# A change to a kernel

A Trainium2 kernel in raw Bass. Each change is traced through the code before it is run; then its result is given, and at the end why.

## The inputs

From the reference program:

~~~python
D_MODEL = 1024
BATCH = 1
SEQ = 512
DEPTH = 4
CHUNK = 64
N_MIXERS = 3
CONV_A_WIDTH = 31
CONV_C_WIDTH = 3
SGU_BLOCK = 128
SGU_HEADS = 8
SGU_WIDTH = 2 * D_MODEL
SGU_GROUP = SGU_WIDTH // SGU_HEADS
D_FF = -(-8 * D_MODEL // (3 * 256)) * 256
D_PLE = 256
ALPHA = (2 * DEPTH) ** 0.25
BETA = (8 * DEPTH) ** -0.25
LN_EPS = 1e-5
N_A = (DEPTH + 2) // 3
N_B = (DEPTH + 1) // 3
N_C = DEPTH // 3
kernel_name = "interleaved_conv_sgu_shortconv_deepnorm_trunk"
_drawn_inputs = setup_inputs
def setup_inputs(seed: int = 0) -> dict:
    key = jax.random.key(seed)
    ks = jax.random.split(key, 32)
    f32 = jnp.float32
    def nrm(k, shape, scale):
        return jax.random.normal(k, shape, f32) * scale
    D, E = D_MODEL, SGU_WIDTH
    return {
        "x": nrm(ks[0], (BATCH, SEQ, D), 1.0),
        "p": nrm(ks[1], (DEPTH, BATCH, SEQ, D_PLE), 1.0),
        "a_w_pw1": nrm(ks[2], (N_A, D, 2 * D), D ** -0.5),
        "a_b_pw1": nrm(ks[3], (N_A, 2 * D), 0.02),
        "a_w_dw": nrm(ks[4], (N_A, CONV_A_WIDTH, D), CONV_A_WIDTH ** -0.5),
        "a_b_dw": nrm(ks[5], (N_A, D), 0.02),
        "a_ln_g": 1.0 + nrm(ks[6], (N_A, D), 0.02),
        "a_ln_b": nrm(ks[7], (N_A, D), 0.02),
        "a_w_pw2": nrm(ks[8], (N_A, D, D), BETA * D ** -0.5),
        "b_w_in": nrm(ks[9], (N_B, D, 2 * E), D ** -0.5),
        "b_b_in": nrm(ks[10], (N_B, 2 * E), 0.02),
        "b_ln_g": 1.0 + nrm(ks[11], (N_B, E), 0.02),
        "b_ln_b": nrm(ks[12], (N_B, E), 0.02),
        "b_w_s": nrm(ks[13], (N_B, SGU_HEADS, SGU_BLOCK, SGU_BLOCK), SGU_BLOCK ** -0.5),
        "b_b_s": 1.0 + nrm(ks[14], (N_B, SGU_HEADS, SGU_BLOCK), 0.02),
        "b_w_out": nrm(ks[15], (N_B, E, D), BETA * E ** -0.5),
        "c_w_in": nrm(ks[16], (N_C, D, 3 * D), D ** -0.5),
        "c_w_conv": nrm(ks[17], (N_C, CONV_C_WIDTH, D), CONV_C_WIDTH ** -0.5),
        "c_w_out": nrm(ks[18], (N_C, D, D), BETA * D ** -0.5),
        "ln1_g": 1.0 + nrm(ks[19], (DEPTH, D), 0.02),
        "ln1_b": nrm(ks[20], (DEPTH, D), 0.02),
        "ln2_g": 1.0 + nrm(ks[21], (DEPTH, D), 0.02),
        "ln2_b": nrm(ks[22], (DEPTH, D), 0.02),
        "ffn_w_gate": nrm(ks[23], (DEPTH, D, D_FF), D ** -0.5),
        "ffn_w_up": nrm(ks[24], (DEPTH, D, D_FF), D ** -0.5),
        "ffn_w_down": nrm(ks[25], (DEPTH, D_FF, D), BETA * D_FF ** -0.5),
        "ple_w_gate": nrm(ks[26], (DEPTH, D, D), D ** -0.5),
        "ple_w_proj": nrm(ks[27], (DEPTH, D_PLE, D), D_PLE ** -0.5),
        "ple_norm_g": 1.0 + nrm(ks[28], (DEPTH, D), 0.02),
    }
def setup_inputs(seed=0):
    import zlib
    import numpy as np
    out = dict(_drawn_inputs(seed))
    spreads = {}
    factors = {'a_b_pw1': 8.0,
     'a_b_dw': 8.0,
     'a_ln_g': 54.896,
     'a_ln_b': 55.532,
     'b_b_in': 8.0,
     'b_ln_g': 64.0,
     'b_ln_b': 64.0,
     'b_b_s': 64.0,
     'ple_norm_g': 3.228,
     'ln1_g': 3.374,
     'ln1_b': 3.429,
     'ln2_g': 3.327,
     'ln2_b': 3.459}
    for name, (base, spread) in spreads.items():
        noise = np.random.default_rng([zlib.crc32(name.encode()), seed]).standard_normal(out[name].shape)
        drawn = base * np.exp(spread * noise) if base else spread * noise
        out[name] = __import__('jax').numpy.asarray(drawn.astype(out[name].dtype))
    for name, factor in factors.items():
        out[name] = (out[name] * factor).astype(out[name].dtype)
    return out
~~~

## The kernel

This version passes the check below. Parts that the changes do not touch are left out, as marked.

~~~python
from contextlib import ExitStack
import concourse.bass as bass
from concourse import mybir
ALU = mybir.AluOpType
ACT = mybir.ActivationFunctionType
F32 = mybir.dt.float32
F32R = mybir.dt.float32r
P = 128
BANK = 512
D_MODEL = 1024
SEQ = 512
DEPTH = 4
CHUNK = 64
X_COLS = 256
TAPS_A = 31
TAPS_C = 3
TAPS_PE = 20
SGU_BLOCK = 128
SGU_HEADS = 8
SGU_WIDTH = 2 * D_MODEL
D_FF = 2816
D_PLE = 256
ALPHA = (2 * DEPTH) ** 0.25
EPS = 1e-5
DT = D_MODEL // P
FT = D_FF // P
ET = SGU_WIDTH // P
TT = SEQ // P
PAD = TAPS_A - 1
UK = 2
RING = 6
TILES = 4
LEAD = 4
HALF = SEQ // 2
SKEW = 4
AHEAD = RING - SKEW
class Group:
    def __init__(self, stage, index, g, unit, units, mark):
        self.stage, self.index, self.g, self.unit, self.units, self.mark = stage, index, g, unit, units, mark
    def used(self, ku):
        return self.mark + ku + 1 if ku < self.units - 1 else self.end()
    def tile(self, j):
        return self.mark + self.units - 1 + j + 1
    def end(self):
        return self.mark + self.units - 1 + TILES
class Stage:
    def __init__(self, kind, layer, k_tiles):
        self.kind, self.layer, self.k_tiles = kind, layer, k_tiles
        self.groups = []
        self.src0 = self.gate0 = self.prod0 = self.norm = self.out0 = self.stats_g = None
# ... lines 51 to 80 left out
    def norm(s):
        s.norm, s.stats_g = at["norm"], at["g"]
        at["norm"] += 1
        freed[at["g"]] = ("var_ready", at["norm"])
        at["g"] += 1
        write(s)
    def norm_halves(s):
        s.norm = at["halves"]
        at["halves"] += 1
    def write(s, tiles=DT):
        s.out0 = at["x"]
        at["x"] += tiles
# ... lines 93 to 121 left out
ROWS = [("ln1_g", DEPTH), ("ln1_b", DEPTH), ("ln2_g", DEPTH), ("ln2_b", DEPTH), ("ple_norm_g", DEPTH),
# ... lines 123 to 125 left out
N_ROWS = 0
# ... lines 127 to 129 left out
ROW_TILES = -(-N_ROWS // P)
N_ROW_DMAS = sum((ROW0[_name] + _n * DT - 1) // P - ROW0[_name] // P + 1 for _name, _n in ROWS)
def trunk(nc, ins, out):
# ... lines 133 to 137 left out
    with ctx:
        base = [nc.sbuf_base]
        def sb(name, words, dt=F32):
            at = -(-base[0] // 32) * 32
            base[0] = at + 4 * words
            return nc.alloc_sbuf_tensor_at(name, [P, words], dt, offset=at), at
        def also(name, words, dt, at):
            return nc.alloc_sbuf_tensor_at(name, [P, words], dt, offset=at)
# ... lines 146 to 148 left out
        xf, _ = sb("xf", DT * SEQ)
# ... lines 150 to 155 left out
        tmp, _ = sb("tmp", 6 * SEQ)
# ... lines 157 to 162 left out
        ones, _ = sb("ones", P)
# ... lines 164 to 166 left out
        psum = ctx.enter_context(nc.psum_tensor("psum", [P, 8 * BANK], F32))
# ... lines 168 to 170 left out
        def tiles(t, m, n=1, width=SEQ):
            return t[:, m * width:(m + n) * width]
        def tile3(t, m, n, width=SEQ):
            return tiles(t, m, n, width).rearrange("p (n s) -> p n s", n=n)
        def many(ap, n):
            return ap.rearrange("p (o w) -> p o w", o=1).broadcast_to([P, n, ap.shape[1]])
        def bank(g, j, n=1):
            b = (g % 2) * TILES + j
            return psum[:, b * BANK:(b + n) * BANK]
        def banks3(g, j, n):
            return bank(g, j, n).rearrange("p (n s) -> p n s", n=n)
        def hcol(ap, h):
            return ap[:, h * HALF:(h + 1) * HALF]
        def tile3h(t, m, n, h):
            return tile3(t, m, n)[:, :, h * HALF:(h + 1) * HALF]
        def pair_bank(g, q, h):
            return bank(g, 2 * h + q).rearrange("p (n s) -> p n s", n=2)
        def pair_banks(g, q):
            return bank(g, 0, TILES).rearrange("p (h q n s) -> p h q n s", h=2, q=2, n=2)[:, :, q]
        def half_bank(s, h, i):
            return bank(s.groups[-1].g + 1 - h, 2 * h + i)
        def by_halves(t, m):
            return tiles(t, m, 2).rearrange("p (n h s) -> p h n s", n=2, h=2)
        def gate_lo(m):
            return (h_hi, DT + m) if m < 6 else (h_lo, DT + m - 6)
        def norm_lo(s, m):
            return (a_lo, m) if s.kind == "mixer_out" else gate_lo(m)
        def col(name, vec, m=0):
            c = ROW0[name] + vec * DT + m
            return prm[:, c:c + 1]
        HL = FT
        CONV_AT = 8 * SEQ
        CW = PAD + SEQ
        conv_x = h_f32[:, CONV_AT:CONV_AT + DT * CW].rearrange("p (m s) -> p m s", m=DT)
        CONV_Y = HL + 8
        PROJ, PROJ_SQ = DT, 0
        V_BIAS, ROW_SUM, B_S, W_T, W_S = HL + 10, HL + 14, HL + 16, HL + 18, HL + 20
        def u_tile(f):
            return (8 + f, h_hi, 8 + f) if f < FT - 8 else (HL + 8 + f - (FT - 8), h_lo, 8 + f - (FT - 8))
# ... lines 210 to 213 left out
        DIAG_A = 2 * DT * SEQ // (TILES * P)
        DIAG_H = CONV_AT // SEQ + -(-DT * CW // SEQ)
        assert TAPS_PE - DIAG_A <= SEQ // P and DIAG_H + TILES <= HL
        def diag(i, k):
            at = (i * DIAG_A + k) * P
            return a_f32[:, at:at + P] if k < DIAG_A else tiles(h_f32, DIAG_H + i)[:, (k - DIAG_A) * P:(k - DIAG_A + 1) * P]
        def following(s):
            return stages[stages.index(s) + 1]
        def lo_of_unit(u):
            return lo_ready, u + 1
# ... lines 224 to 227 left out
        def slot_freed(u):
            return pe_done, used[u - RING]
        def ffn_in(layer):
            return next(s for s in stages if s.kind == "ffn_in" and s.layer == layer)
        def sem(name):
            return ctx.enter_context(nc.semaphore(name))
# ... lines 234 to 236 left out
        pe_done = sem("pe_done")
# ... lines 238 to 255 left out
        z_pair = sem("z_pair")
        sq_first = sem("sq_first")
        sq_pair = sem("sq_pair")
        first_summed = sem("first_summed")
        half_sums = sem("half_sums")
        half_stats = sem("half_stats")
# ... lines 262 to 317 left out
            def __init__(self, eng, s):
                self.eng, self.s, self.n = eng, s, 0
            def add(self, ins_):
                ins_.then_inc(self.s, 1)
                self.n += 1
            def settle(self, back=0):
                if self.n > back:
                    self.eng.wait_ge(self.s, self.n - back)
# ... lines 326 to 350 left out
            def load(u, parts):
                if u >= RING:
                    sp.wait_ge(*slot_freed(u))
                dst = raw_u[u % RING].rearrange("p (a n) -> p a n", a=UK)
                for to, view in parts:
                    sp.dma_start(dst[to], view).then_inc(raw_landed[u % RING], 16)
            def parts_of(s, grp, k0):
                rows, whole = slice(k0, k0 + UK), slice(None)
                if s.kind == "ffn_in":
                    both = [ins[name][s.layer].rearrange("(a p) n -> p a n", p=P) for name in ("ffn_w_gate", "ffn_w_up")]
                    return [((whole, whole, slice(256 * i, 256 * (i + 1))),
                             view[:, rows, 256 * grp.index:256 * (grp.index + 1)]) for i, view in enumerate(both)]
                view, columns = w_src(s)
                starts = [c + step * grp.index for c, step in columns]
                if len(starts) == 2:
                    return [((whole, whole, slice(256 * i, 256 * (i + 1))), view[:, rows, c:c + 256])
                            for i, c in enumerate(starts)]
                return [((whole, i), view[:, k0 + i, starts[0]:starts[0] + BANK]) for i in range(UK)]
            def load_x(c):
                sp.dma_start(x_in.rearrange("p (t d) -> p t d", t=TT)[:, :, c * X_COLS:(c + 1) * X_COLS],
                             ins["x"][0].rearrange("(t p) d -> p t d", p=P)[:, :, c * X_COLS:(c + 1) * X_COLS])\
                  .then_inc(x_landed[c], 16)
# ... lines 373 to 413 left out
        def _(pool):
            pool.memset(ident[:, :], 0.0).then_inc(const_ready, 1)
            pool.memset(ones[:, :], 1.0 / D_MODEL).then_inc(const_ready, 1)
            pool.wait_ge(const_ready, 1)
            pool.affine_select(out=ident[:, :], in_=ident[:, :], compare_op=ALU.not_equal, fill=1.0,
                               base=0, pattern=[[-1, P]], channel_multiplier=1).then_inc(const_ready, 1)
        @block.tensor
        def _(pe):
            pe.wait_ge(const_ready, 3)
            def turn_x(m):
                pe.wait_ge(x_landed[m * P // X_COLS], 16)
                if m >= TILES:
                    pe.wait_ge(xf_ready, m - TILES + 1)
                for t in range(TT):
                    last = pe.transpose(bank(1, m % TILES)[:, t * P:(t + 1) * P],
                                        x_in[:, t * D_MODEL + m * P:t * D_MODEL + (m + 1) * P], ident[:, :])
                last.then_inc(x_t_done, 1)
            def turn_rows():
                pe.wait_ge(row_landed, 16 * N_ROW_DMAS)
                pe.wait_ge(xf_ready, DT)
                for r in range(ROW_TILES):
                    k = min(P, N_ROWS - r * P)
                    pe.transpose(psum[:, TILES * BANK + r * P:TILES * BANK + r * P + k],
                                 h_f32[0:k, CONV_Y * SEQ + r * P:CONV_Y * SEQ + (r + 1) * P],
                                 ident[0:k, 0:k]).then_inc(prm_t_done, 1)
            def take_half(g):
                if g >= 2:
                    name, count = freed[g - 2]
                    pe.wait_ge(by_name[name], count)
                elif g == 1:
                    pe.wait_ge(prm_ready, 2)
            def operands(slot, a, j, hi, lo, by_token):
                if by_token:
                    return (*(x[:, j * P:(j + 1) * P] for x in (hi, lo)),
                            *(x[slot][:, a * BANK:(a + 1) * BANK] for x in (hi_u, lo_u)))
                return (*(x[slot][:, a * BANK + j * P:a * BANK + (j + 1) * P] for x in (hi_u, lo_u)), hi, lo)
            def unit_by_k(s, grp, ku, waits):
                slot, by_token = (grp.unit + ku) % RING, s.kind == "sgu_v"
                first = grp.unit == 0
                for a in range(UK):
# ... lines 454 to 458 left out
                    if waits:
                        pe.wait_ge(x_hi_ready, s.src0 + k + 1)
                        for j in range(TILES):
                            st_hi, st_lo, mv_hi, mv_lo = operands(slot, a, j, hi, lo, by_token)
                            st, mv = (st_hi, mv_lo) if by_token else (st_lo, mv_hi)
                            pe.matmul(bank(grp.g, j), st, mv, start=(k == 0), stop=False)
                            pe.matmul(bank(grp.g, j), st_hi, mv_hi, start=False, stop=False)
                        pe.wait_ge(x_ready, s.src0 + k + 1)
                        for j in range(TILES):
                            st_hi, st_lo, mv_hi, mv_lo = operands(slot, a, j, hi, lo, by_token)
                            st, mv = (st_lo, mv_hi) if by_token else (st_hi, mv_lo)
                            done = pe.matmul(bank(grp.g, j), st, mv, start=False, stop=False)
                        continue
                    for j in range(TILES):
                        st_hi, st_lo, mv_hi, mv_lo = operands(slot, a, j, hi, lo, by_token)
                        pe.matmul(bank(grp.g, j), st_lo, mv_hi, start=(k == 0), stop=False)
                        pe.matmul(bank(grp.g, j), st_hi, mv_lo, start=False, stop=False)
                        done = pe.matmul(bank(grp.g, j), st_hi, mv_hi, start=False, stop=False)
                done.then_inc(pe_done, 1)
            def unit_by_tile(s, grp, ku, waits):
# ... lines 479 to 482 left out
                    pe.wait_ge(x_ready, s.src0 + (ku + 1) * UK)
                for j in range(TILES):
                    for a in range(UK):
                        k = ku * UK + a
                        st_hi, st_lo, mv_hi, mv_lo = operands(slot, a, j, *source(s, k), by_token)
                        pe.matmul(bank(grp.g, j), st_lo, mv_hi, start=(k == 0), stop=False)
                        pe.matmul(bank(grp.g, j), st_hi, mv_lo, start=False, stop=False)
                        done = pe.matmul(bank(grp.g, j), st_hi, mv_hi, start=False, stop=(a == UK - 1))
                    done.then_inc(pe_done, 1)
            def source(s, k):
                if s.kind in ("conv_in", "sgu_u", "sgu_v", "short_in", "short_gate", "ffn_out"):
                    return tiles(h_hi, k), tiles(h_lo, k)
                if s.kind == "ple_gate":
                    t, m = gate_lo(k)
                    return tiles(a_hi, k), tiles(t, m)
                if s.kind == "mixer_out" and s.layer % 3 == 1:
                    hi = tiles(h_hi, k) if k < DT else tiles(h_lo, k - DT)
                    _, t, m = u_tile(k)
                    return hi, tiles(t, m)
                if s.kind == "ple_proj":
                    return tiles(pt_hi, k), tiles(pt_lo, k)
                return tiles(a_hi, k), tiles(a_lo, k)
            def centre(s):
                pe.wait_ge(ysum_ready, s.norm + 1)
                take_half(s.stats_g)
                pe.matmul(bank(s.stats_g, 0), ones_r[:, :], ysum[:, :], start=True, stop=True).then_inc(centre_done, 1)
            def stats(s):
                n = s.norm
                sum_z, sum_sq = bank(s.stats_g, 1), bank(s.stats_g, 2)
                z7 = tiles(h_f32, CONV_Y + DT - 1)
                pe.wait_ge(sums_ready, 2 * n + 1)
                pe.matmul(sum_z, ones[:, :], tiles(tmp, 5), start=True, stop=False)
                pe.wait_ge(z_ready, 5 * n + 5)
                pe.matmul(sum_z, ones[:, :], z7, start=False, stop=True).then_inc(stats_done, 1)
                pe.wait_ge(sq_ready, 5 * n + 5)
                pe.matmul(sum_sq, ones[:, :], tiles(tmp, 3), start=True, stop=False)
                pe.wait_ge(sums_ready, 2 * n + 2)
                pe.matmul(sum_sq, ones[:, :], tiles(tmp, 4), start=False, stop=True).then_inc(stats_done, 1)
            def centre_half(s, h):
                pe.wait_ge(y_ready, 2 * s.norm + h + 1)
                if s.kind == "ffn_out" and h == 0:
                    pe.wait_ge(proj_freed, 2 * s.layer + 2)
                pe.matmul(hcol(bank(s.groups[-1].g + 1, h), 0), ones_r[:, :], hcol(ysum, h),
                          start=True, stop=True).then_inc(y_centred, 1)
            def stats_half(s, h):
                e = 2 * s.norm + h
                pe.wait_ge(half_sums, 2 * e + 1)
                pe.matmul(hcol(half_bank(s, h, 0), 0), ones[:, :], hcol(tiles(tmp, 5), h), start=True, stop=True)\
                    .then_inc(half_stats, 1)
                pe.wait_ge(half_sums, 2 * e + 2)
                pe.matmul(hcol(half_bank(s, h, 1), 0), ones[:, :], hcol(tiles(tmp, 4), h), start=True, stop=True)\
                    .then_inc(half_stats, 1)
            def rms_sum(s):
                pe.wait_ge(rms_sums, s.layer + 1)
                pe.matmul(bank(s.groups[-1].g + 1, 2), ones[:, :], tiles(a_f32, PROJ_SQ), start=True, stop=True)\
                    .then_inc(rms_done, 1)
            def half_term(grp, slot, a, j, h, st, mv, start=False, stop=False):
                w = st[slot][:, a * BANK + j * P:a * BANK + (j + 1) * P]
                return pe.matmul(hcol(bank(grp.g, 2 * h + j // 2), j % 2), w, hcol(mv, h), start=start, stop=stop, skip_group_check=True)
            def half_by_k(s, grp, ku, h, normed=None, between=None):
                slot = (grp.unit + ku) % RING
                for a in range(UK):
                    k = ku * UK + a
                    hi, lo = source(s, k)
                    if normed is not None:
                        pe.wait_ge(half_hi, DT * (2 * normed.norm + h) + k + 1)
                    for j in range(TILES):
                        half_term(grp, slot, a, j, h, lo_u, hi, start=(k == 0 and j % 2 == 0))
                        half_term(grp, slot, a, j, h, hi_u, hi)
                    if normed is not None:
                        pe.wait_ge(half_lo, TILES * (2 * normed.norm + h) + k // 2 + 1)
                    for j in range(TILES):
                        done = half_term(grp, slot, a, j, h, hi_u, lo)
                    if a == 0 and between is not None:
                        between()
                return done
            def half_by_tile(s, grp, ku, h, signal, normed=None):
                slot = (grp.unit + ku) % RING
                if normed is not None:
                    pe.wait_ge(half_hi, DT * (2 * normed.norm + h) + (ku + 1) * UK)
                    pe.wait_ge(half_lo, TILES * (2 * normed.norm + h) + ku + 1)
                for j in range(TILES):
                    for a in range(UK):
                        hi, lo = source(s, ku * UK + a)
                        half_term(grp, slot, a, j, h, lo_u, hi)
                        half_term(grp, slot, a, j, h, hi_u, lo)
                        done = half_term(grp, slot, a, j, h, hi_u, hi, stop=(a == UK - 1))
                    done.then_inc(signal, 1)
            def last_group(s, grp):
                whole = grp.units - SKEW
                for ku in range(whole):
                    pe.wait_ge(*lo_of_unit(grp.unit + ku))
                    half_by_k(s, grp, ku, 0)
                    half_by_k(s, grp, ku, 1).then_inc(pe_done, 1)
                    if ku == 0:
                        centre_half(s, 0)
                        centre_half(s, 1)
# ... lines 580 to 588 left out
                for ku in range(whole, grp.units - 1):
                    half_by_k(s, grp, ku, 1, between=(lambda: stats_half(s, 0)) if ku == whole + 1 else None)\
                        .then_inc(pe_done, 1)
                half_by_tile(s, grp, grp.units - 1, 1, pe_done)
            def first_groups(s, grp, second, normed):
                take_half(grp.g)
                for ku in range(grp.units):
                    pe.wait_ge(*lo_of_unit(grp.unit + ku))
                    half_by_k(s, grp, ku, 0, normed, (lambda: stats_half(normed, 1)) if ku == 2 else None)
                take_half(second.g)
                for ku in range(AHEAD):
# ... lines 600 to 612 left out
            def embed(s):
                name, count = freed[s.groups[0].g - 1]
                pe.wait_ge(by_name[name], count)
                pe.wait_ge(p_landed, 16 * (s.layer + 1))
                for k in range(2):
                    o = bank(s.groups[0].g + 1, k)
                    for t in range(TT):
                        last = pe.transpose(o[:, t * P:(t + 1) * P],
                                            p_raw[:, t * D_PLE + k * P:t * D_PLE + (k + 1) * P], ident[:, :])
                    last.then_inc(pt_done, 1)
            def group(s, grp):
                for ku in range(grp.units):
                    pe.wait_ge(*lo_of_unit(grp.unit + ku))
                    if s.kind == "ffn_out" and grp.index == 0:
                        pe.wait_ge(hidden_ready, len(ffn_in(s.layer).groups) * s.layer + ku + 1)
                    if s.kind == "ple_proj" and grp.index == 0:
                        pe.wait_ge(pt_ready, 2 * (s.layer + 1))
                    waits = grp.index == 0 and s.kind not in ("ffn_out", "ple_proj")
                    (unit_by_tile if ku == grp.units - 1 else unit_by_k)(s, grp, ku, waits)
                    if s.kind == "ffn_out" and ku == 6:
                        embed(s)
            turn_x(0)
            turn_x(1)
            for s in stages:
                for grp in s.groups:
# ... lines 638 to 646 left out
                    if s.kind == "sgu_v" and grp.index == 0:
                        take_half(s.table_g)
                        pe.wait_ge(sgu_landed, 48)
                        for h in range(SGU_HEADS):
                            last = pe.transpose(bank(s.table_g, 0, 2)[:, h * P:(h + 1) * P],
                                                tiles(h_f32, W_S, 2)[:, h * P:(h + 1) * P], ident[:, :])
                        last.then_inc(ws_t_done, 1)
                    if s.kind == "sgu_v" and grp.index == 1:
                        pe.wait_ge(ws_t_ready, 1)
                        for i in range(2):
                            last = pe.matmul(bank(s.table_g, 2 + i), ones[:, :], tiles(h_f32, W_T + i),
                                             start=True, stop=True)
                        last.then_inc(rowsum_done, 1)
                if s.kind == "conv_in":
                    take_half(s.taps_g)
                    for i in range(TILES):
                        pe.wait_ge(prod_ready, s.prod0 + 3 + i // 2)
                        pe.wait_ge(diag_ready, TILES * (s.layer // 3) + i + 1)
                        for k in range(TAPS_PE):
                            last = pe.matmul(bank(s.taps_g, i), diag(i, k), conv_x[:, TILES + i, k:k + SEQ],
                                             start=(k == 0), stop=(k == TAPS_PE - 1))
                        last.then_inc(taps_done, 1)
                        if i == 2:
                            centre(s)
                    stats(s)
                if s.kind == "sgu_u":
                    pe.wait_ge(v_ready, TT)
                    for f in range(ET):
# ... lines 675 to 678 left out
                        for t in range(TT):
                            last = pe.matmul(bank(g, f % TILES)[:, t * P:(t + 1) * P],
                                             v[:, t, f * P:(f + 1) * P],
                                             tiles(h_f32, W_T, 2)[:, head * P:(head + 1) * P], start=True, stop=True)
                        last.then_inc(mix_done, 1)
            for half in range(2):
                g = stages[-1].groups[half].g
                pe.wait_ge(gate_ready, totals["gate"] - 2 + 2 * half)
                for m in range(TILES * half, TILES * (half + 1)):
                    pe.wait_ge(upd_ready, DT * (DEPTH - 1) + m + 1)
                    for t in range(TT):
                        last = pe.transpose(bank(g, t)[:, (m % TILES) * P:(m % TILES + 1) * P],
                                            xf[:, m * SEQ + t * P:m * SEQ + (t + 1) * P], ident[:, :])
                last.then_inc(out_t_done, 1)
        @block.scalar
        def _(act):
            own = Steps(act, act_step)
            act.wait_ge(const_ready, 3)
            def split(u):
                act.wait_ge(raw_landed[u % RING], 32 * (u // RING + 1))
                act.copy(hi_u[u % RING], raw_u[u % RING]).then_inc(hi_ready, 1)
            split_end = [0]
            def split_to(end):
                for u in range(split_end[0], min(end, totals["unit"])):
                    split(u)
                split_end[0] = max(end, split_end[0])
            act.copy(ones_r[:, :], ones[:, :]).then_inc(prm_ready, 1)
            for m in range(DT):
                if m % UK == 0:
                    split_to(m // UK + 1)
                act.wait_ge(xf_ready, m + 1)
                act.copy(tiles(h_hi, m), tiles(xf, m)).then_inc(x_hi_ready, 1)
            split_to(RING)
            act.wait_ge(prm_t_done, ROW_TILES)
            act.copy(prm[:, 0:N_ROWS], psum[:, TILES * BANK:TILES * BANK + N_ROWS]).then_inc(prm_ready, 1)
            act.wait_ge(prm_ready, 2)
            def load_sqrt():
                own.settle()
                own.add(act.activation(small[:, 120:121], ones[:, 0:1], ACT.Sqrt))
            def norm_first(s, z):
                n = s.norm
                act.wait_ge(centre_done, n + 1)
                act.activation(mean[:, :], bank(s.stats_g, 0), ACT.Copy, scale=2.0).then_inc(centre_saved, 1)
                act.wait_ge(z_ready, 5 * n + 1)
                act.activation(tiles(tmp, 0, 4), z(0, 4), ACT.Square).then_inc(sq_ready, 1)
            def embed(s, k):
                act.wait_ge(pt_done, 2 * s.layer + k + 1)
                act.copy(tiles(pt_hi, k), bank(s.groups[0].g + 1, k)).then_inc(pt_hi_ready, 1)
            def half_centre(s, h):
                act.wait_ge(y_centred, 2 * s.norm + h + 1)
                act.activation(hcol(mean, h), hcol(bank(s.groups[-1].g + 1, h), 0), ACT.Copy, scale=2.0)\
                    .then_inc(centre_kept, 1)
            def half_first_squares(s, h):
                act.wait_ge(z_centred, 2 * s.norm + h + 1)
                act.activation(tile3h(tmp, 0, 4, h), tile3h(xf, 0, 4, h), ACT.Square).then_inc(sq_first, 1)
            def half_squares(s, h):
                act.wait_ge(first_summed, 2 * s.norm + h + 1)
                for q in range(2):
                    act.wait_ge(z_pair, 4 * s.norm + 2 * h + q + 1)
                    act.activation(tile3h(tmp, 2 * q, 2, h), tile3h(xf, TILES + 2 * q, 2, h), ACT.Square)\
                        .then_inc(sq_pair, 1)
            def half_moments(s, h):
                at = hcol(half_bank(s, h, 0), 0)
                act.wait_ge(half_stats, 2 * (2 * s.norm + h) + 1)
                act.activation(hcol(var, h), at, ACT.Square).then_inc(half_mean, 1)
                act.copy(hcol(mean, h), at).then_inc(half_mean, 1)
            def half_root(s, h):
                act.wait_ge(half_var, 2 * s.norm + h + 1)
                act.activation(hcol(var, h), hcol(var, h), ACT.Sqrt).then_inc(half_std, 1)
            def half_affine_pair(s, h, q):
                e = 2 * s.norm + h
# ... lines 750 to 760 left out
            def split_more(n=1):
                split_to(split_end[0] + n)
# ... lines 763 to 780 left out
            def norm_second(s, z):
                n = s.norm
                act.wait_ge(part_summed, n + 1)
                for j in range(TILES):
                    act.wait_ge(z_ready, 5 * n + 2 + j)
                    act.activation(tiles(tmp, j), z(TILES + j, 1), ACT.Square).then_inc(sq_ready, 1)
            def norm_root(s):
                n = s.norm
                load_sqrt()
                act.wait_ge(stats_done, 2 * n + 1)
                act.activation(var[:, :], bank(s.stats_g, 1), ACT.Square).then_inc(mean_saved, 1)
                act.copy(mean[:, :], bank(s.stats_g, 1)).then_inc(mean_saved, 1)
                act.wait_ge(var_ready, n + 1)
                act.activation(var[:, :], var[:, :], ACT.Sqrt).then_inc(std_ready, 1)
            def norm_finish(s, z, func, gain, bias, vec, out_hi):
                n = s.norm
                for m in range(DT):
                    act.wait_ge(norm_ready, DT * n + m + 1)
                    affine = {"bias": col(bias, vec, m), "scale": col(gain, vec, m)}
                    act.activation(tiles(out_hi, m), z(m, 1), func, **affine).then_inc(x_hi_ready, 1)
                    act.wait_ge(x_hi_ready, s.out0 + m + 1)
                    act.activation(z(m, 1), z(m, 1), func, **affine).then_inc(affine_ready, 1)
            def hi_of(ready, count, out, tile):
                act.wait_ge(ready, count)
                act.copy(out, tile).then_inc(x_hi_ready, 1)
            def ffn_in_epilogue(s, grp):
                hidden = slice(2 * SEQ * grp.index, 2 * SEQ * (grp.index + 1))
                act.wait_ge(pe_done, grp.tile(1))
                if grp.index < 2:
                    act.activation(by_halves(tmp, 2 * (grp.g % 2)), pair_banks(grp.g, 0), ACT.Silu).then_inc(gate_ready, 1)
                else:
                    act.activation(tiles(tmp, 2 * (grp.g % 2), 2), bank(grp.g, 0, 2), ACT.Silu).then_inc(gate_ready, 1)
                act.wait_ge(prod_ready, s.prod0 + grp.index + 1)
                act.copy(h_hi[:, hidden], tiles(tmp, 4, 2)).then_inc(prod_hi, 1)
            def epilogue(s, grp):
# ... lines 816 to 818 left out
                if s.kind == "conv_in":
                    for i in range(2):
                        act.wait_ge(pe_done, grp.tile(2 + i))
                        ins_ = act.activation(tiles(tmp, 2 * (g % 2) + i), bank(g, 2 + i), ACT.Sigmoid,
                                              bias=col("a_b_pw1", 2 * (s.layer // 3) + 1, 2 * grp.index + i))
                        own.add(ins_) if i == 0 else ins_.then_inc(gate_ready, 1)
                    for k in range(TAPS_PE):
                        ins_ = act.activation(diag(grp.index, k), ident[:, :], ACT.Copy,
                                              scale=col("a_w_dw", s.layer // 3 * TAPS_A + k, TILES + grp.index))
                        own.add(ins_) if k < TAPS_PE - 1 else ins_.then_inc(diag_ready, 1)
                    if grp.index == 3:
                        y = lambda m, n: tiles(h_f32, CONV_Y + m, n)
# ... lines 831 to 835 left out
                if s.kind == "short_in":
                    act.wait_ge(pe_done, grp.tile(1))
# ... lines 838 to 842 left out
                if s.kind == "sgu_u":
                    for j in range(TILES):
                        f = TILES * grp.index + j
                        act.wait_ge(pe_done, grp.tile(j))
                        ins_ = act.activation(tiles(h_f32, u_tile(f)[0]), bank(g, j), ACT.Gelu_apprx_tanh,
                                              bias=col("b_b_in", f // DT, f % DT))
                        own.add(ins_) if j < TILES - 1 else ins_.then_inc(gelu_u, 1)
                    if grp.index == 3:
                        for f in range(ET):
# ... lines 852 to 860 left out
                if s.kind == "ple_gate":
                    if grp.index == 1:
                        act.wait_ge(upd_ready, DT * s.layer + TILES)
                    for h in range(2):
                        act.wait_ge(pe_done, grp.tile(2 * h + 1))
# ... lines 866 to 869 left out
            def proj_squares(s, i):
                act.wait_ge(proj_freed, 2 * s.layer + i + 1)
                act.activation(tiles(a_f32, PROJ_SQ + TILES * i, 4), tiles(a_f32, PROJ + TILES * i, 4), ACT.Square)\
                    .then_inc(proj_sq, 1)
            def mixer_out(s):
                first, last = s.groups
                split_to(first.unit + first.units + LEAD)
                for h in range(2):
                    half_centre(s, h)
                    half_first_squares(s, h)
                split_to(last.unit + last.units + AHEAD)
                last_group(s)
            def ffn_out_first(s):
                grp = s.groups[0]
                split_to(grp.unit + 9)
                embed(s, 0)
                embed(s, 1)
                split_to(grp.unit + grp.units + LEAD)
            def ple_proj(s):
                for i in range(2):
                    proj_squares(s, i)
                    split_more()
            def ffn_out_last(s):
                grp = s.groups[0]
                for h in range(2):
                    half_centre(s, h)
                for h in range(2):
                    half_first_squares(s, h)
                split_more(4)
                load_sqrt()
                act.wait_ge(rms_var, s.layer + 1)
                act.activation(var[:, :], var[:, :], ACT.Sqrt).then_inc(rms_std, 1)
                split_to(grp.unit + grp.units + AHEAD)
                last_group(s)
# ... lines 904 to 920 left out
        def _(dve):
            own = Steps(dve, dve_step)
            def lo_of(ready, count, out_lo, x, out_hi):
                dve.wait_ge(ready, count)
                dve.tensor_tensor(out_lo, x, out_hi.bitcast(F32), ALU.subtract).then_inc(x_ready, 1)
            lo_end = [0]
            def weight_lo(u):
                dve.wait_ge(hi_ready, u + 1)
                dve.tensor_tensor(lo_u[u % RING], raw_u[u % RING], hi_u[u % RING].bitcast(F32), ALU.subtract)\
                   .then_inc(lo_ready, 1)
            def lo_to(end):
                for u in range(lo_end[0], min(end, totals["unit"])):
                    weight_lo(u)
                lo_end[0] = max(end, lo_end[0])
            def lo_more(n=1):
                lo_to(lo_end[0] + n)
            for m in range(0, DT, UK):
                for i in range(m, m + UK):
                    dve.wait_ge(x_t_done, i + 1)
                    dve.tensor_copy(tiles(xf, i), bank(1, i % TILES)).then_inc(xf_ready, 1)
                lo_to(m // UK + 1)
                for i in range(m, m + UK):
                    dve.wait_ge(xf_ready, i + 1)
                    lo_of(x_hi_ready, i + 1, tiles(h_lo, i), tiles(xf, i), tiles(h_hi, i))
            lo_to(RING)
            dve.wait_ge(prm_ready, 2)
            def three(ap, n):
                return ap.rearrange("p (n s) -> p n s", n=n)
            def norm_centre_sum(z):
                own.settle()
                own.add(dve.tensor_tensor(tiles(tmp, 4, 2), z(0, 2), z(2, 2), ALU.add))
                own.settle()
                dve.tensor_tensor(ysum[:, :], tiles(tmp, 4), tiles(tmp, 5), ALU.add).then_inc(ysum_ready, 1)
            def norm_sums(s, z):
                n = s.norm
                dve.wait_ge(z_ready, 5 * n + 1)
                own.add(dve.tensor_tensor(tiles(tmp, 4, 2), z(0, 2), z(2, 2), ALU.add))
                own.settle()
                own.add(dve.tensor_tensor(tiles(tmp, 5), tiles(tmp, 4), tiles(tmp, 5), ALU.add))
                dve.wait_ge(sq_ready, 5 * n + 1)
                own.add(dve.tensor_tensor(tiles(tmp, 0, 2), tiles(tmp, 0, 2), tiles(tmp, 2, 2), ALU.add))
                own.settle()
                dve.tensor_tensor(tiles(tmp, 4), tiles(tmp, 0), tiles(tmp, 1), ALU.add).then_inc(part_summed, 1)
            def norm_last(s, z, g, complete):
                n = s.norm
                sum_z, sum_sq = tiles(tmp, 5), tiles(tmp, 4)
                dve.wait_ge(part_summed, n + 1)
                own.settle()
                def add(total, what, done=None):
                    own.settle()
                    ins_ = dve.tensor_tensor(total, total, what, ALU.add)
                    own.add(ins_) if done is None else ins_.then_inc(done, 1)
                for j in range(TILES):
                    dve.wait_ge(*complete(j))
                    dve.tensor_tensor(z(TILES + j, 1), bank(g, j), z(TILES + j, 1), ALU.add).then_inc(z_ready, 1)
                    if j >= 1:
                        dve.wait_ge(z_ready, 5 * n + 1 + j)
                        add(sum_z, z(TILES + j - 1, 1), sums_ready if j == 3 else None)
                    if j >= 2:
                        dve.wait_ge(sq_ready, 5 * n + j)
                        add(sum_sq, tiles(tmp, j - 2))
                dve.wait_ge(sq_ready, 5 * n + 4)
                add(sum_sq, tiles(tmp, 2), sums_ready)
            def norm_root(s, z):
                n = s.norm
                dve.wait_ge(mean_saved, 2 * n + 2)
                own.add(dve.tensor_tensor(z(0, 1), z(0, 1), mean[:, :], ALU.subtract))
                dve.wait_ge(stats_done, 2 * n + 2)
                dve.scalar_tensor_tensor(var[:, :], bank(s.stats_g, 2), EPS, var[:, :], ALU.add, ALU.subtract)\
                   .then_inc(var_ready, 1)
                own.add(dve.tensor_tensor(z(1, 1), z(1, 1), mean[:, :], ALU.subtract))
                dve.wait_ge(std_ready, n + 1)
                own.add(dve.reciprocal(rstd[:, :], var[:, :]))
            def norm_finish(s, z, out_hi, out_lo):
                n = s.norm
                for m in range(DT + 1):
                    if m < DT:
                        if m >= 2:
                            own.add(dve.tensor_tensor(z(m, 1), z(m, 1), mean[:, :], ALU.subtract))
                        own.settle()
                        dve.tensor_tensor(z(m, 1), z(m, 1), rstd[:, :], ALU.mult).then_inc(norm_ready, 1)
                    if m >= 1:
                        lo_of(affine_ready, DT * n + m, tiles(out_lo, m - 1), z(m - 1, 1), tiles(out_hi, m - 1))
            def last_enter(s, grp):
                for q in range(2):
                    dve.wait_ge(pe_done, grp.tile(2 * q + 1))
                    z = tiles(xf, 2 * q, 2)
                    own.add(dve.scalar_tensor_tensor(z, z, ALPHA, bank(grp.g, 2 * q, 2), ALU.mult, ALU.add))
                own.settle()
                for h in range(2):
                    own.add(dve.tensor_tensor(tile3h(tmp, 4, 2, h), tile3h(xf, 0, 2, h), tile3h(xf, 2, 2, h), ALU.add))
                    own.settle()
                    dve.tensor_tensor(hcol(ysum, h), hcol(tiles(tmp, 4), h), hcol(tiles(tmp, 5), h), ALU.add)\
                       .then_inc(y_ready, 1)
            def half_centre(s, h):
                dve.wait_ge(centre_kept, 2 * s.norm + h + 1)
                z = tile3h(xf, 0, 4, h)
                dve.tensor_tensor(z, z, many(hcol(mean, h), 4), ALU.subtract).then_inc(z_centred, 1)
                z = tile3h(xf, 4, 4, h)
                own.add(dve.scalar_tensor_tensor(z, z, ALPHA, many(hcol(mean, h), 4), ALU.mult, ALU.subtract))
            def half_first_sums(s, h):
                dve.wait_ge(z_centred, 2 * s.norm + h + 1)
                own.add(dve.tensor_tensor(tile3h(tmp, 4, 2, h), tile3h(xf, 0, 2, h), tile3h(xf, 2, 2, h), ALU.add))
                own.settle()
                t4, t5 = hcol(tiles(tmp, 4), h), hcol(tiles(tmp, 5), h)
                own.add(dve.tensor_tensor(t5, t4, t5, ALU.add))
                dve.wait_ge(sq_first, 2 * s.norm + h + 1)
                own.add(dve.tensor_tensor(tile3h(tmp, 0, 2, h), tile3h(tmp, 0, 2, h), tile3h(tmp, 2, 2, h), ALU.add))
                own.settle()
                dve.tensor_tensor(t4, hcol(tiles(tmp, 0), h), hcol(tiles(tmp, 1), h), ALU.add)\
                   .then_inc(first_summed, 1)
            def half_evict(s, grp, h):
                own.settle()
                for q in range(2):
                    if h == 0:
                        dve.wait_ge(half_done, TILES * s.norm + 2 * q + 2)
                    else:
                        dve.wait_ge(pe_done, grp.tile(2 * q + 1))
                    z = tile3h(xf, TILES + 2 * q, 2, h)
                    dve.tensor_tensor(z, pair_bank(grp.g, q, h), z, ALU.add).then_inc(z_pair, 1)
            def half_sums_of(s, h):
                n = s.norm
                t4, t5 = hcol(tiles(tmp, 4), h), hcol(tiles(tmp, 5), h)
                dve.wait_ge(first_summed, 2 * n + h + 1)
                for j in range(TILES):
                    dve.wait_ge(z_pair, 4 * n + 2 * h + j // 2 + 1)
                    own.settle()
                    ins_ = dve.tensor_tensor(t5, t5, hcol(tiles(xf, TILES + j), h), ALU.add)
                    own.add(ins_) if j < 3 else ins_.then_inc(half_sums, 1)
                dve.wait_ge(sq_pair, 4 * n + 2 * h + 2)
                own.add(dve.tensor_tensor(tile3h(tmp, 0, 2, h), tile3h(tmp, 0, 2, h), tile3h(tmp, 2, 2, h), ALU.add))
                own.settle()
                own.add(dve.tensor_tensor(t4, t4, hcol(tiles(tmp, 0), h), ALU.add))
                own.settle()
                dve.tensor_tensor(t4, t4, hcol(tiles(tmp, 1), h), ALU.add).then_inc(half_sums, 1)
            def half_less_mean(s, h, q):
                z = tile3h(xf, 2 * q, 2, h)
                own.add(dve.tensor_tensor(z, z, many(hcol(mean, h), 2), ALU.subtract))
            def half_root(s, h):
                e = 2 * s.norm + h
                dve.wait_ge(half_mean, 2 * e + 2)
                half_less_mean(s, h, 0)
                dve.wait_ge(half_stats, 2 * e + 2)
                dve.scalar_tensor_tensor(hcol(var, h), hcol(half_bank(s, h, 1), 0), EPS, hcol(var, h),
                                         ALU.add, ALU.subtract).then_inc(half_var, 1)
                half_less_mean(s, h, 1)
                dve.wait_ge(half_std, e + 1)
                own.add(dve.reciprocal(hcol(rstd, h), hcol(var, h)))
            def half_scale(s, h, q):
                if q >= 2:
                    half_less_mean(s, h, q)
                own.settle()
                z = tile3h(xf, 2 * q, 2, h)
                dve.tensor_tensor(z, z, many(hcol(rstd, h), 2), ALU.mult).then_inc(half_norm, 1)
            def half_lo_pair(s, h, q):
                dve.wait_ge(half_affine, DT * (2 * s.norm + h) + 2 * q + 2)
                t, m = norm_lo(s, 2 * q)
                dve.tensor_tensor(tile3h(t, m, 2, h), tile3h(xf, 2 * q, 2, h), tile3h(a_hi.bitcast(F32), 2 * q, 2, h),
                                  ALU.subtract).then_inc(half_lo, 1)
            def last_finish(s, grp):
                half_evict(s, grp, 0)
                half_sums_of(s, 0)
                if s.kind == "mixer_out" and grp.units == SKEW:
                    half_first_sums(s, 1)
                half_root(s, 0)
                half_scale(s, 0, 0)
                half_scale(s, 0, 1)
                half_lo_pair(s, 0, 0)
                lo_more()
                half_scale(s, 0, 2)
# ... lines 1091 to 1105 left out
            def mixer_out(s):
                first, last = s.groups
                lo_to(last.unit + LEAD - 1)
                last_enter(s, first)
                lo_to(last.unit + LEAD)
                half_centre(s, 0)
                half_first_sums(s, 0)
                half_centre(s, 1)
                if last.units > SKEW:
                    half_first_sums(s, 1)
                lo_to(last.unit + last.units + AHEAD)
                last_finish(s, last)
            def ffn_out_first(s):
                grp = s.groups[0]
                lo_to(grp.unit + 9)
                embed(s, 0)
                embed(s, 1)
                lo_to(grp.unit + grp.units + LEAD - 1)
                last_enter(s, grp)
                lo_more()
            def ple_proj(s):
                for i in range(2):
                    proj_out(s, i)
                    lo_more()
            def ffn_out_last(s):
                grp = s.groups[0]
                for h in range(2):
                    half_centre(s, h)
                    half_first_sums(s, h)
                lo_more()
                rms_sum(s)
                lo_more(3)
                rms_scale(s)
                lo_to(grp.unit + grp.units + AHEAD)
                last_finish(s, grp)
            def rms_sum(s):
                sq = PROJ_SQ
                dve.wait_ge(proj_sq, 2 * s.layer + 2)
                own.add(dve.tensor_tensor(tiles(a_f32, sq, 4), tiles(a_f32, sq, 4), tiles(a_f32, sq + 4, 4), ALU.add))
                own.settle()
                own.add(dve.tensor_tensor(tiles(a_f32, sq, 2), tiles(a_f32, sq, 2), tiles(a_f32, sq + 2, 2), ALU.add))
                own.settle()
                dve.tensor_tensor(tiles(a_f32, sq), tiles(a_f32, sq), tiles(a_f32, sq + 1), ALU.add).then_inc(rms_sums, 1)
            def rms_scale(s):
                dve.wait_ge(rms_done, s.layer + 1)
                dve.tensor_scalar(var[:, :], bank(s.groups[-1].g + 1, 2), EPS, None, ALU.add).then_inc(rms_var, 1)
                dve.wait_ge(rms_std, s.layer + 1)
                own.add(dve.reciprocal(rstd[:, :], var[:, :]))
                own.settle()
                pr = three(tiles(a_f32, PROJ, DT), DT)
                own.add(dve.tensor_tensor(pr, pr, many(rstd[:, :], DT), ALU.mult))
                own.settle()
            def embed(s, k):
                dve.wait_ge(pt_hi_ready, 2 * s.layer + k + 1)
                dve.tensor_tensor(tiles(pt_lo, k), bank(s.groups[0].g + 1, k), tiles(pt_hi, k).bitcast(F32), ALU.subtract)\
                   .then_inc(pt_ready, 1)
            def proj_out(s, i):
                dve.wait_ge(pe_done, s.groups[i].end())
                dve.tensor_copy(tiles(a_f32, PROJ + TILES * i, 4), bank(s.groups[i].g, 0, 4)).then_inc(proj_freed, 1)
            def convolve(s, m0, w_name, w0, first, end, taps, bias, fresh=True, lo_end_at=0):
                for k in range(first, end):
                    if k > first and (k - first) % 3 == 0:
                        lo_to(min(lo_end[0] + 1, lo_end_at))
                    for m in (m0, m0 + 1):
# ... lines 1170 to 1175 left out
                        elif k == first and fresh:
                            own.add(dve.tensor_scalar(y, x, w, None, ALU.mult))
                        else:
                            own.add(dve.scalar_tensor_tensor(y, x, w, y, ALU.mult, ALU.add))
            def gated_input(s, grp):
                gate = tiles(tmp, 2 * (grp.g % 2), 2)
                dve.wait_ge(gate_ready, s.gate0 + grp.index + 1)
                for i in range(2):
                    m = 2 * grp.index + i
                    ins_ = dve.scalar_tensor_tensor(conv_x[:, m, PAD:PAD + SEQ], bank(grp.g, i),
                                                    col("a_b_pw1", 2 * (s.layer // 3), m), tiles(gate, i),
                                                    ALU.add, ALU.mult)
                    own.add(ins_) if i == 0 else ins_.then_inc(prod_ready, 1)
                dve.wait_ge(prod_ready, s.prod0 + grp.index + 1)
            def ffn_in_epilogue(s, grp):
# ... lines 1191 to 1196 left out
                dve.wait_ge(pe_done, grp.tile(3))
# ... lines 1198 to 1206 left out
            def epilogue(s, grp):
# ... lines 1208 to 1287 left out
                if s.kind == "ple_gate":
                    for j in range(TILES + 1):
                        m = TILES * grp.index + j
                        if j < TILES:
# ... lines 1292 to 1295 left out
                            own.settle()
                            dve.tensor_tensor(tiles(xf, m), tiles(xf, m), tiles(tmp, j), ALU.add).then_inc(upd_ready, 1)
                        if j >= 1 and s.layer < DEPTH - 1:
                            lo_of(x_hi_ready, s.out0 + m, tiles(h_lo, m - 1), tiles(xf, m - 1), tiles(h_hi, m - 1))
# ... lines 1300 to 1320 left out
            def shift_of(f):
                return tiles(h_f32, V_BIAS, 4)[:, f * P:(f + 1) * P]
# ... lines 1323 to 1356 left out
_INS = ["x", "p", "a_w_pw1", "a_b_pw1", "a_w_dw", "a_b_dw", "a_ln_g", "a_ln_b", "a_w_pw2",
# ... lines 1358 to 1360 left out
def kernel(**inputs):
# ... lines 1362 to 1366 left out
    for name in _INS:
        a = _np.ascontiguousarray(inputs[name])
        arrays[f"in_{name}_dram"] = a
        ins[name] = nc.dram_tensor(f"in_{name}_dram", a.shape, mybir.dt.from_np(a.dtype), kind="ExternalInput").ap()
    out = nc.dram_tensor("out_0_dram", (1, SEQ, D_MODEL), F32, kind="ExternalOutput").ap()
# ... lines 1372 to 1375 left out
~~~

## The check

Each version is built for the chip and then run in the instruction-level simulator with its race detector on. The run must end, and the outputs must be finite and agree with the reference within bounds. A version can fail by a data race, a semaphore race, a deadlock, NaN or inf, wrong values, a read of memory that it has not written, or a refusal by the build. The simulator fills memory that was never written with NaN and refuses most reads of bytes that still belong to an earlier tile.

## Change 1, to the kernel above

~~~diff
--- before.py
+++ after.py
@@ -525,13 +525,19 @@
                 pe.matmul(hcol(bank(s.groups[-1].g + 1, h), 0), ones_r[:, :], hcol(ysum, h),
                           start=True, stop=True).then_inc(y_centred, 1)
             def stats_half(s, h):
-                e = 2 * s.norm + h
-                pe.wait_ge(half_sums, 2 * e + 1)
-                pe.matmul(hcol(half_bank(s, h, 0), 0), ones[:, :], hcol(tiles(tmp, 5), h), start=True, stop=True)\
-                    .then_inc(half_stats, 1)
-                pe.wait_ge(half_sums, 2 * e + 2)
-                pe.matmul(hcol(half_bank(s, h, 1), 0), ones[:, :], hcol(tiles(tmp, 4), h), start=True, stop=True)\
-                    .then_inc(half_stats, 1)
+                sum_z, sum_sq = hcol(half_bank(s, h, 0), 0), hcol(half_bank(s, h, 1), 0)
+                if h == 0:
+                    pe.wait_ge(half_sums, 3 * s.norm + 1)
+                else:
+                    pe.wait_ge(first_summed, 2 * s.norm + 2)
+                    pe.wait_ge(z_pair, 4 * s.norm + 2 * h + 1)
+                last = pe.matmul(sum_z, ones[:, :], hcol(tiles(tmp, 5), h), start=True, stop=(h == 0))
+                for j in range(TILES if h == 1 else 0):
+                    pe.wait_ge(z_pair, 4 * s.norm + 2 * h + j // 2 + 1)
+                    last = pe.matmul(sum_z, ones[:, :], hcol(tiles(xf, TILES + j), h), start=False, stop=(j == TILES - 1))
+                last.then_inc(half_stats, 1)
+                pe.wait_ge(half_sums, 3 * s.norm + h + 2)
+                pe.matmul(sum_sq, ones[:, :], hcol(tiles(tmp, 4), h), start=True, stop=True).then_inc(half_stats, 1)
             def rms_sum(s):
                 pe.wait_ge(rms_sums, s.layer + 1)
                 pe.matmul(bank(s.groups[-1].g + 1, 2), ones[:, :], tiles(a_f32, PROJ_SQ), start=True, stop=True)\
@@ -1042,7 +1048,7 @@
                 n = s.norm
                 t4, t5 = hcol(tiles(tmp, 4), h), hcol(tiles(tmp, 5), h)
                 dve.wait_ge(first_summed, 2 * n + h + 1)
-                for j in range(TILES):
+                for j in range(TILES if h == 0 else 0):
                     dve.wait_ge(z_pair, 4 * n + 2 * h + j // 2 + 1)
                     own.settle()
                     ins_ = dve.tensor_tensor(t5, t5, hcol(tiles(xf, TILES + j), h), ALU.add)
~~~

### Trace

1. The diff has two hunks.
 - `stats_half(s, h)` on PE: for h=1 the mean's sum is now five matmuls, `tmp` tile 5 plus `xf` tiles 4 to 7. They accumulate in `half_bank(s, 1, 0)` and wait on `first_summed` and `z_pair`. The `half_sums` thresholds go from 4 to 3 per norm.
 - `half_sums_of(s, h)` on DVE: the loop that adds `xf` tiles 4 to 7 into `t5` runs only for h=0. One `half_sums` increment, four adds, four `z_pair` waits and four settles disappear for h=1.

2. Does the `half_sums` arithmetic agree? For h=0 the loop increments at j=3 and the closing `t4` add increments once, giving 2. For h=1 only the closing add remains, giving 1, so the total is 3 per norm.
 - Norm 0: PE waits for 1 and 2 (h=0), then 0+1+2=3 (h=1).
 - Norm 1: DVE brings 4, 5, 6; PE waits for 4, 5, 6.
 - Norm 7, for example: 22, 23, 24 on both sides.
 All increments come from DVE in program order, and each sits behind waits. No printed line other than `stats_half` waits on `half_sums`. The count holds.

3. `half_stats`: `half_moments` waits for `2 * (2 * s.norm + h) + 1`, and DVE's `half_root` for `2 * e + 2`. The new code puts one increment on `last` and one on the `sum_sq` matmul, so there are still two per half. For h=0 `range(0)` leaves `last` as the single matmul with `stop=True`. For h=1 `last` is the j=3 matmul with `stop=True`. PE matmuls complete in program order, so this increment covers all five.

4. Is `t5` complete when PE reads it for h=1? In `half_first_sums(s, 1)` the line `own.add(dve.tensor_tensor(t5, t4, t5, ALU.add))` precedes an `own.settle()`, and after that comes the `t4` add that increments `first_summed`. The settle waits for every own step, so the `t5` write has finished before that increment can occur. The count is 2n+1 after h=0 and 2n+2 after h=1, and PE waits for `2 * s.norm + 2`. So `t5` is visible and holds tiles 0+1+2+3.

5. Are `xf` tiles 4 to 7, half 1, ready when read? `half_evict` for h=1 increments `z_pair` to 4n+3 (q=0, tiles 4 and 5) and 4n+4 (q=1, tiles 6 and 7). PE waits `4n + 2 + j // 2 + 1`: j=0 and 1 give 4n+3; j=2 and 3 give 4n+4. With n=0 these are 3, 3, 4, 4. Each matmul reads only the pair already written. The value is bank + (ALPHA·x − mean), exactly what the deleted DVE adds used.

6. Which bank takes the sum, and is it free? `half_bank(s, 1, 0)` is `bank(g + 1 - 1, 2)`, the last group's own bank 2. There `half_term` left tiles j=0 and 1 of half 1. `start=True` here would destroy results not yet evicted, so the question is whether bank 2 has been read. `pair_bank(g, 0, 1)` is `bank(g, 2)`, and its read is the q=0 eviction that raises `z_pair` to 4n+3. PE waits for `4 * s.norm + 2 * h + 1` = 4n+3 before the first matmul. That explicit line closes it.
 While PE writes bank 2, DVE may still read bank 3 for q=1. That is another bank, and the Trainium skill's PSUM page confines collisions to one bank and quadrant. The first write to bank 3 is `sum_sq`, behind `half_sums` 3n+3. That follows `sq_pair` 4n+4, hence `z_pair` 4n+4, hence the q=1 eviction.

7. Does the accumulation survive? `start=True` clears the bits of bank 2 and the matmul sets those of columns 0:256; the four with `start=False` add there. The five are issued consecutively inside `stats_half`. The surrounding `first_groups` matmuls use `grp.g`, the other half of PSUM, for h=0. No second opener enters bank 2 meanwhile. The earlier groups in bank 2 ended with `stop=(a == UK - 1)` in `half_by_tile`. Operands are F32 `ones` and F32 `xf`, each [128, 256] moving, within a bank; `stats` uses the same dtype pair for an accumulated sum.

8. Could a later write overtake the new PE reads of `xf`? DVE first touches tiles 4 to 7, half 1, again in `half_less_mean(s, 1, q)` with q≥2. That comes after `half_root(s, 1)`, whose first line waits `half_mean` 2e+2. ACT raises that only after `half_stats` 2e+1, the j=3 matmul's completion. ACT's Square of those tiles is only a read. Its affine writes are partly left out, though they use DVE's normalized tiles. For `t5`, the same `half_mean` chain separates the first matmul from any later DVE reuse of `tmp` tile 5.

9. What did the removed waits on DVE protect? In h=1 the next operation is the pair add on `tmp` tiles 0 to 3, after `sq_pair` 4n+4. Its previous DVE readers and writers end before `first_summed` 2n+2, waited at the top of `half_sums_of`. `t4` was written by the `first_summed` operation itself, so the same wait covers it, and `own.settle()` separates the remaining chain.
 The dropped `z_pair` wait also ordered DVE's eviction writes before its later `half_less_mean`. ACT's `half_squares` waits for `z_pair` 4n+4 before raising `sq_pair` to 4n+4, so that order survives through ACT.

10. Can PE block for ever? `stats_half(normed, 1)` is called at the same place, `ku == 2`. The new waits, `first_summed` 2n+2 and `z_pair` 4n+4, belong to DVE operations earlier than the old `half_sums` ones, which themselves waited for them. DVE's eviction needs `pe_done` from `half_by_tile(..., 1, pe_done)`, issued earlier on PE. ACT's squares precede `sum_sq` as before. Parts of `last_finish` and `first_groups` are left out, but a weaker demand at an unchanged point adds no cycle.

11. Numerically, the five products with 1/1024 sum to the same mean in fp32; only the order of additions changes. `sum_sq` is untouched. `half_centre`, `rms_sum` and the h=0 path keep their operands.

12. Weighing: no fault survived. The riskiest access is the early `start=True` into bank 2 of the last group, closed by `pe.wait_ge(z_pair, 4 * s.norm + 2 * h + 1)`. Next is the PE read of `xf`, released by `half_stats` through `half_mean`. The forecast is that the version passes; the residual doubt is in the left-out lines of `last_finish`.

Verdict before the run: it passes the check (chance of passing: 92 in 100).

### Result

The version passed the check. It also gave the right result on a Trainium2 chip.

## Why change 1 passed

A near version failed with a data race:

~~~text
PsumBankConflict: PSUM bank conflict (core 0): PE WRITE(psum) and the earlier DVE READ(psum) both use PSUM bank 6, partitions 0-31, and nothing orders them: the earlier instruction is DVE instruction #306 and engine PE is only synchronized with DVE instructions through #305.
Prior Instruction I-19309 : DVE TensorTensor wait:S[pe_done]>=40 out=[dt.float32@xf_52_set+2304:[[4096, 128], [512, 2], [1, 256]]] in=[dt.float32@psum_set+3072:[[4096, 128], [1, 512]], dt.float32@xf_52_set+2304:[[4096, 128], [512, 2], [1, 256]]] op=AluOpType.add  update:S[z_pair]++1
[cut]
~~~

From that version to this one:

~~~diff
--- before.py
+++ after.py
@@ -531,4 +531,5 @@
                 else:
                     pe.wait_ge(first_summed, 2 * s.norm + 2)
+                    pe.wait_ge(z_pair, 4 * s.norm + 2 * h + 1)
                 last = pe.matmul(sum_z, ones[:, :], hcol(tiles(tmp, 5), h), start=True, stop=(h == 0))
                 for j in range(TILES if h == 1 else 0):
~~~

The change is easiest to break at its first h=1 matmul, which uses `start=True` on `half_bank(s, 1, 0)`. That is `bank(s.groups[-1].g, 2)`, where the last group's half-1 results for j=0 and 1 wait to be evicted by `pair_bank(grp.g, 0, 1)`.

What keeps it right is `pe.wait_ge(z_pair, 4 * s.norm + 2 * h + 1)`. At h=1 this is 4n+3, the increment carried by that eviction.

The near version lacks only this line. There `first_summed` 2n+2 was the last wait before the matmul, and that increment precedes the eviction on DVE. The in-loop `z_pair` wait for j=0 has the same threshold, but stood after the first write.

The message names the pair. PE's write meets DVE #306, which reads `psum_set+3072` (3072/512 = bank 6, so bank 2 of an odd g) into `xf` offset 2304 = 4·512 + 256 (tile 4, half 1) and increments `z_pair`; PE was synchronized only through #305.

The deciding rule is in the message and in the Trainium skill's PSUM page: two engines must not be in one bank and quadrant unordered. The page adds that hardware does not stall; no chip run of the near version is shown. An overwrite before eviction would also lose sums (not run).

The trace in hindsight. The forecast was right. Step 6 decided it: it identified bank 2 as still holding half-1 results and closed it with the line that the near version lacks. Recounted: `half_sums` 2+1 = 3 per norm, `z_pair` thresholds 3, 3, 4, 4 at n=0, two `half_stats` per half. Step 7 takes the next group to be in the other half of PSUM, which rests on the left-out group numbering; steps 8 and 10 lean on the left-out parts of `last_finish` and `first_groups`. The simulator pass covers those doubts for this kernel, and the chip run gave the right result.

To carry over. When an accumulation is moved to PE and its first matmul targets a bank that another engine is still evicting, check that a wait on that eviction stands before the `start=True` matmul, not only before the later operands' matmuls.
